# A change to a kernel

A Trainium2 kernel in raw Bass. Each change is traced through the code before it is run; then its result is given, and at the end why.

## The inputs

From the reference program:

~~~python
D_MODEL = 1024
BATCH = 1
SEQ = 128
DEPTH = 4
DEC_BATCH = 1
DEC_SEQ = 256
PAST_LEN = 128
GRID_W = 64
N_MIXERS = 3
N_HEADS = 16
N_KV_HEADS = 4
HEAD_DIM = 64
Q_PER_KV = N_HEADS // N_KV_HEADS
QKV_DIM = (N_HEADS + 2 * N_KV_HEADS) * HEAD_DIM
WINDOW = 128
BLOCK = 128
ROPE_THETA = 10000.0
MLA_HEADS = 16
MLA_Q_LORA = 384
MLA_KV_LORA = 256
MLA_NOPE = 64
MLA_ROPE = 32
MLA_V = 64
N_EXPERTS = 16
N_GROUPS = 4
EXPERTS_PER_GROUP = N_EXPERTS // N_GROUPS
TOP_K = 2
D_EXPERT = 256
EPS = 1e-6
N_LAYERS_A = (DEPTH + 2) // 3
N_LAYERS_B = (DEPTH + 1) // 3
N_LAYERS_C = DEPTH // 3
kernel_name = 'hybrid_dit_prefix_denoise_step'
~~~

The reference program's inputs, by name, type and shape:

~~~text
x_prompt: float32 [1, 128, 1024]
x_sample: float32 [1, 256, 1024]
cache_swa_k: float32 [1, 2, 128, 4, 64]
cache_swa_v: float32 [1, 2, 128, 4, 64]
cache_qkn_k: float32 [1, 1, 128, 4, 64]
cache_qkn_v: float32 [1, 1, 128, 4, 64]
cache_mla_ckv: float32 [1, 1, 128, 256]
cache_mla_kpe: float32 [1, 1, 128, 32]
c: float32 [1, 1024]
c_ctx: float32 [1024]
w_mod: float32 [4, 1024, 6144]
b_mod: float32 [4, 6144]
norm_mix: float32 [4, 1024]
norm_ffn: float32 [4, 1024]
swa_wqkv: float32 [2, 1024, 1536]
swa_wo: float32 [2, 1024, 1024]
swa_sink: float32 [2, 16]
qkn_wqkv: float32 [1, 1024, 1536]
qkn_wo: float32 [1, 1024, 1024]
qkn_qnorm: float32 [1, 64]
qkn_knorm: float32 [1, 64]
mla_wdq: float32 [1, 1024, 384]
mla_qnorm: float32 [1, 384]
mla_wuq: float32 [1, 384, 1536]
mla_wdkv: float32 [1, 1024, 288]
mla_kvnorm: float32 [1, 256]
mla_wukv: float32 [1, 256, 2048]
mla_wo: float32 [1, 1024, 1024]
w_router: float32 [1024, 16]
router_bias: float32 [16]
moe_w_gate: float32 [4, 16, 1024, 256]
moe_w_up: float32 [4, 16, 1024, 256]
moe_w_down: float32 [4, 16, 256, 1024]
final_norm: float32 [1024]
~~~

## The kernel

This version passes the check below. Parts that the changes do not touch are left out, as marked.

~~~python
from contextlib import ExitStack
import numpy as np
import concourse.bass as bass
from concourse import mybir
F32 = mybir.dt.float32
U32 = mybir.dt.uint32
ALU = mybir.AluOpType
ACT = mybir.ActivationFunctionType
AX = mybir.AxisListType
P = 128
D = 1024
KC = D // P
DEPTH = 4
KINDS = [0, 1, 2, 0]
STACK = [0, 0, 0, 1]
NB = 3
COND = [0, 1, 1]
NT = NB * P
H, G, DH = 16, 4, 64
E, DE = 16, 256
UC = 256
# ... lines 22 to 24 left out
WIDE, NARROW = 3 * TILE, 2 * TILE
SIZES = [WIDE] * (2 * FIXED) + [NARROW] * (E - 2 * FIXED)
# ... lines 27 to 32 stand in the diff
SLOT_ROWS = SLOTS + E * FURTHER
VC = 704
QKV_ORDER = (4, 0, 1, 2, 3, 5)
# ... lines 36 to 42 left out
def host_constants():
# ... lines 44 to 49 left out
        both = np.stack([np.cos(ang), np.sin(ang)], axis=1).astype(np.float32)
        return both.reshape(2, P, d).transpose(1, 0, 2)
    r, c = np.arange(P)[:, None], np.arange(P)[None, :]
    masks = np.stack([np.where(c <= r, 0.0, NEG), np.where(c >= r, 0.0, NEG)], axis=1)
# ... lines 54 to 60 stand in the diff
                                      np.where(r + P * np.arange(PASSES)[None] < FURTHER,
                                               r + P * np.arange(PASSES)[None], BIG)], axis=1))
    return {k: np.ascontiguousarray(v, dtype=np.float32) for k, v in out.items()}
def mixer_units(L):
    if KINDS[L] < 2:
        return [("qkv", u) for u in QKV_ORDER] + [("wo", u) for u in range(4)]
    return ([("dq", 0), ("dq", 1), ("dkv", 0), ("dkv", 1)] + [("uq", u) for u in range(3)]
            + [("ukv", u) for u in range(2)] + [("wo", u) for u in range(4)])
# ... lines 69 to 79 stand in the diff
        at += n
    assert at == 16
# ... lines 82 to 85 left out
def opening(L):
    steps = []
    for b in range(NB):
        steps += [("norm", b)] + [("unit", u) for u in projections(L)[2 * b:2 * b + 2]]
    return steps
def opened_units(L):
    return mixer_units(L)[:len(projections(L))]
def layer_units(L):
    mods, opened = mod_units(L), opened_units(L)
    units = list(mods["first"]) + [(name, L, u) for name, u in opened]
    for key in opened:
# ... lines 97 to 120 left out
        for key in units:
# ... lines 122 to 125 left out
    for L in range(DEPTH):
        mods, opened = mod_units(L), opened_units(L)
# ... lines 128 to 153 left out
        take(key, min(range(R), key=lambda s: free_at[s]))
# ... lines 155 to 157 left out
    for L in range(DEPTH):
        for key in layer_units(L):
            take_main(key)
        free_at[8:13] = [ends["heads", L]] * 5
        for key in moe_units(L):
# ... lines 163 to 172 left out
def plan_jobs():
# ... lines 174 to 180 stand in the diff
                order += [(("norm", 2 * L, at, half), alt[half]) for half in range(2)]
            else:
                order += [((part, L, at, 0), alt[n % 2])]
# ... lines 184 to 209 left out
    jobs, count = {}, {"v": 0, "a": 0, "p": 0, "w": 0}
    for n, (key, eng) in enumerate(order):
        count[eng] += 1
        jobs[key] = (n, eng, count[eng])
    by_index = [jobs[key] for key, _ in order]
    return jobs, by_index
def build(nc, A):
    ring_place = plan_ring()
    jobs, job_at = plan_jobs()
    ctx = ExitStack()
    with ctx:
        def sb(name, shape):
            return ctx.enter_context(nc.sbuf_tensor(name, shape, F32))
        def sem(name):
            return ctx.enter_context(nc.semaphore(name))
        ring = sb("ring", [P, R, KC * UC])
        x = sb("x", [P, NB, D])
        xn = sb("xn", [P, NB, D])
        hT = sb("hT", [P, KC, NT])
        work = sb("work", [P, NB * 1536 + 8 * NT])
        V = sb("V", [P, 4, D])
        pp = sb("pp", [P, 2, 2, 896])
        kT = sb("kT", [P, 4, 4 * P])
        gbc = sb("gbc", [P, 2, 2, D])
        kc = sb("kc", [P, 4, 2, DH])
        ident = sb("ident", [P, P])
# ... lines 236 to 238 left out
        first = sb("first", [P, 20])
# ... lines 240 to 242 left out
        m_in = sb("m_in", [32, 2, P])
        gT = sb("gT", [P, 67])
        modc = sb("modc", [P, 4, KC, 2])
# ... lines 246 to 252 stand in the diff
        small = sb("small", [P, 128])
# ... lines 254 to 259 left out
        before = sb("before", [P, P])
# ... lines 261 to 272 left out
        wk = sb("wk", [P, 2, NB])
        row_f = sb("row_f", [P, 2, NB])
# ... lines 275 to 280 stand in the diff
        over = ctx.enter_context(nc.sbuf_tensor("over", [1, 2 * DEPTH + 3], U32))
        ov_f = sb("ov_f", [P, 4])
# ... lines 283 to 296 stand in the diff
        qlT = hT[:, 0:3, :]
        ckvT = hT[:, 3:6, :].rearrange("p a n -> p (a n)")[:, 0:1024].rearrange("p (c n) -> p c n", c=2)
        oT = xn[:, :, :].rearrange("p a n -> p (a n)").rearrange("p (k n) -> p k n", k=KC)
# ... lines 300 to 305 left out
        scaled = ([xn[:, b, :] for b in range(NB)],
                  [kT[:, :, :].rearrange("p a n -> p (a n)")[:, b * D:(b + 1) * D] for b in range(2)] + [squares[:, 2304:2304 + D]])
        sil = squares[:, 0:512].rearrange("p (s n) -> p s n", s=2)
        act_sb = squares[:, 512:1024].rearrange("p (s n) -> p s n", s=2)
# ... lines 310 to 316 stand in the diff
            "p (a b e) -> p a b e", a=12, b=NB)
        bank = [ctx.enter_context(nc.psum_tensor(f"bank{i}", [P, 512], F32)) for i in range(8)]
# ... lines 319 to 326 stand in the diff
        raw_silu, raw_ready, mod_ready, mod_full = (sem(s) for s in
            ("raw_silu", "raw_ready", "mod_ready", "mod_full"))
        sumsq, rstd_ready, xn_ready, wo_mul, x_mixed, x_moe_v = (sem(s) for s in
            ("sumsq", "rstd_ready", "xn_ready", "wo_mul", "x_mixed", "x_moe_v"))
        head_sq, head_ms, head_rstd, roped_v, qk_ready = (sem(s) for s in
            ("head_sq", "head_ms", "head_rstd", "roped_v", "qk_ready"))
        max_ready, probs, pt_full, pt_a, pt_v, o_full, o_ready, esink_done, rden_ready, r_full, r_copied = (sem(s) for s in
# ... lines 334 to 336 left out
        freed = {"v": freed_v, "a": freed_a, "p": probs, "w": wo_mul}
        (gates_ready, au_full, sil_full, act_full, acT_full, acT_ready, y_full, y_a, y_v, ys_free) = (sem(s) for s in
            ("gates_ready", "au_full", "sil_full", "act_full", "acT_full", "acT_ready", "y_full", "y_a", "y_v",
             "ys_free"))
        rows_ready, wk_ready, over_ready, h_out, xT_full, xT_a, xT_v, zero_set, zeroed, held_ready = (sem(s) for s in
            ("rows_ready", "wk_ready", "over_ready", "h_out", "xT_full", "xT_a", "xT_v", "zero_set",
             "zeroed", "held_ready"))
        g_in, y_out = [sem("g_in0"), sem("g_in1")], [sem("y_out0"), sem("y_out1")]
        (ov_idx_ready, ov_g_in, ov_xT_full, ov_xT_ready, ov_w_in, ov_au_full, ov_sil,
         ov_act, ov_acT_full, ov_acT_ready, ov_y_full, ov_y, ov_y_out) = (sem(s) for s in
# ... lines 347 to 352 stand in the diff
            n = jobs[key][0]
            if n >= 4:
                _, eng, cnt = job_at[n - 4]
                pe.wait_ge(freed[eng], cnt)
        def wait_bank_full(eng, key):
            eng.wait_ge(bank_full, jobs[key][0] + 1)
        def wait_evacuated(eng, *keys):
            for name in "va":
                cnt = [jobs[k][2] for k in keys if jobs[k][1] == name]
                if cnt:
                    eng.wait_ge(freed[name], max(cnt))
# ... lines 364 to 392 left out
        SW = {0: 0, 3: 1}
# ... lines 394 to 409 left out
        def dest(key):
# ... lines 411 to 438 left out
            if key[0] == "hrow":
# ... lines 440 to 452 stand in the diff
                if after is not None:
                    after(gone)
        def turned(odd, half):
            return pp[:, 1, odd, :].rearrange("p (a n) -> p a n", n=P)[:, half:7:2, :]
        def turn_act(act, n, slot):
            act.wait_ge(acT_full, n + 1)
            nc.scalar.copy(actT[:, slot], bank[2][:, 0:2 * P].rearrange("p (c n) -> p c n", c=2)).then_inc(acT_ready, 1)
# ... lines 460 to 467 left out
        def _(sp):
            def fill(key, src, dst_cols, shape):
                slot, before = ring_place[key]
# ... lines 471 to 544 left out
        def _(pool):
            chain = [0]
            def link(ins):
                chain[0] += 1
                ins.then_inc(p_chain, 1)
                pool.wait_ge(p_chain, chain[0])
# ... lines 551 to 567 left out
            def load_columns(L, s):
# ... lines 569 to 573 left out
                pool.dma_start(m_in[:, s, :], src).then_inc(mod_cols_in, 16)
# ... lines 575 to 578 left out
            pool.sem_inc(ys_free, 2)
            pool.sem_inc(ov_done, 1)
# ... lines 581 to 587 stand in the diff
            def norm_power(n, b):
# ... lines 589 to 591 left out
            for L in range(DEPTH):
# ... lines 593 to 640 left out
                if L == 0:
                    pool.wait_ge(zeroed, 16 * BLOCKS)
                for b in range(NB):
                    for k in range(2):
                        nc.gpsimd.indirect_dma_start(h_slots, rows_at(row_of[:, k, b:b + 1]), xn[:, b, :], None,
                                                     bounds_check=last_slot, oob_is_err=False).then_inc(h_out, 16)
                pool.wait_ge(h_out, 96 * (L + 1))
                def block_in(blk):
# ... lines 649 to 666 stand in the diff
                    if blk > 0:
# ... lines 668 to 674 stand in the diff
                    nc.gpsimd.indirect_dma_start(xg[:, 0, :], None, h_slots, rows_at(ov_idx[:, 0:1]),
                                                 bounds_check=last_slot, oob_is_err=False).then_inc(ov_g_in, 16)
                    pool.wait_ge(ov_y, n + 1)
                    pool.sem_inc(ov_issued, 1)
                    nc.gpsimd.indirect_dma_start(y_beyond, rows_at(ov_idx[:, 1:2]), ys[:, 0, :], None,
                                                 bounds_check=last_beyond, oob_is_err=False).then_inc(ov_y_out, 16)
                    pool.wait_ge(ov_y_out, (n + 1) * 16)
# ... lines 682 to 697 stand in the diff
                pool.wait_ge(xn_ready, 3 * 2 * DEPTH + b + 1)
                dst = A["y_prompt"][0] if b == 0 else A["y_sample"][0, (b - 1) * P:b * P, :]
                pool.dma_start(dst, xn[:, b, :]).then_inc(out_done, 16)
            pool.wait_ge(out_done, 48)
            pool.wait_ge(states, 32 * DEPTH)
        @block.scalar
        def _(act):
            chain = [0]
            def link(ins):
                chain[0] += 1
                ins.then_inc(a_chain, 1)
                act.wait_ge(a_chain, chain[0])
            def free(ins):
                ins.then_inc(freed_a, 1)
# ... lines 712 to 718 left out
            def norm_in(n, b):
                if n == 0:
                    act.wait_ge(x_in, 32)
                elif n % 2:
                    act.wait_ge(x_mixed, 12 * (n // 2) + 4 * b + 4)
                else:
                    act.wait_ge(x_moe_v, 3 * (n // 2 - 1) + b + 1)
                nc.scalar.activation(scaled[n % 2][b], x[:, b, :], ACT.Square,
                                     accum_out=small[:, b:b + 1]).then_inc(sumsq, 1)
# ... lines 728 to 736 left out
            def mods_out(units):
                for key in mods_done(units):
                    at = mod_at(key[1], key[2])
                    act.wait_ge(mod_full, at + 1)
                    pass_on(act, key)
                    if at >= 2:
                        act.wait_ge(mod_stored[at % 2], 16 * (at // 2))
                    nc.scalar.copy(m_out[:, at % 2, :], bank[6 + at % 2][:, 0:UC]).then_inc(mod_copied, 1)
                    act.wait_ge(mod_copied, at + 1)
                    act.dma_start(m_all[at].rearrange("t r n -> (t r) n"), m_out[:, at % 2, :])\
                       .then_inc(mod_stored[at % 2], 16)
# ... lines 748 to 761 left out
            act.sem_inc(acT_ready, 1)
            act.sem_inc(y_a, 1)
            act.sem_inc(xT_a, 1)
            act.sem_inc(ov_y_full, 1)
            act.wait_ge(cond_in, 16 * 7)
            nc.scalar.activation(raw[0:16, 0:P], raw[0:16, 0:P], ACT.Silu).then_inc(raw_silu, 1)
            mods_out([("mod", 0, 0, 3), ("mod", 0, 1, 3)])
            for L in range(DEPTH):
# ... lines 770 to 784 stand in the diff
                        if kind == 1 and u < 5:
                            wait_evacuated(act, *[("qkv", L, u, b) for b in range(NB)])
# ... lines 787 to 791 left out
                else:
                    evacuate(*[("lat", L, u, b) for u in range(4) for b in (1, 2)])
                    wait_evacuated(act, *[("lat", L, u, b) for u in range(4) for b in range(NB)])
                    for b in range(NB):
                        nc.scalar.activation(squares[:, 448 * b:448 * b + 384], ql[:, b, :], ACT.Square, scale=384 ** -0.5,
                                             accum_out=small[:, 8 + b:9 + b])
                        last = nc.scalar.activation(kT[:, b, 0:256], ckv[:, b, 0:256], ACT.Square,
# ... lines 799 to 893 left out
                for blk in range(BLOCKS):
# ... lines 895 to 899 left out
                    act.wait_ge(act_full, n + 1)
                    nc.scalar.activation(sil[:, slot, :], bank[slot][:, 0:DE], ACT.Silu).then_inc(sil_full, 1)
                    if blk < BLOCKS - 1:
# ... lines 903 to 908 stand in the diff
                    act.wait_ge(ov_au_full, n + 1)
                    nc.scalar.activation(sil[:, 0, :], bank[0][:, 0:DE], ACT.Silu).then_inc(ov_sil, 1)
                    act.wait_ge(ov_acT_full, n + 1)
# ... lines 912 to 920 stand in the diff
        def _(dve):
            V_ = nc.vector
            chain = [0]
            def link(ins):
                chain[0] += 1
                ins.then_inc(v_chain, 1)
                dve.wait_ge(v_chain, chain[0])
            def free(ins):
                ins.then_inc(freed_v, 1)
# ... lines 930 to 940 left out
            def norm_out(n, b):
                s, c, key = n % 2, COND[b], ("norm", n, b, 0)
                wait_bank_full(dve, key)
                for k in range(4):
# ... lines 945 to 956 stand in the diff
                wait_bank_full(dve, key)
                src = job_bank(key)[:, 0:n]
                free(V_.tensor_copy(dst, src.rearrange("p (c k) -> p c k", c=2) if n == 16 else src))
            dve.wait_ge(const_in, 16 * 18)
            for w in range(2):
                V_.tensor_scalar(sink[:, w, 1, :], sink[:, w, 0, :], -1.0, None, ALU.mult)
            dve.sem_inc(act_full, 2)
            dve.sem_inc(y_v, 1)
            dve.sem_inc(xT_v, 1)
            link(V_.memset(over_f[:, :], 0.0))
# ... lines 967 to 977 stand in the diff
                dve.wait_ge(mod_ready, 2 * L + s + 1)
# ... lines 979 to 1050 left out
            def slot_rows(L, picks):
# ... lines 1052 to 1054 left out
                dve.wait_ge(freed_v, jobs[key][2])
# ... lines 1056 to 1060 left out
                V_.tensor_tensor(rt[:, 6], picks[0], rt[:, 10], ALU.mult)
                link(V_.tensor_tensor(rt[:, 7], picks[1], rt[:, 10], ALU.mult))
# ... lines 1063 to 1075 stand in the diff
                link(V_.tensor_tensor(rt[:, 7], picks[1], s_, ALU.mult))
                link(V_.tensor_reduce(wk[:, :, :], rt[:, 6:8], AX.X, ALU.add))
# ... lines 1078 to 1096 left out
            for L in range(DEPTH):
# ... lines 1098 to 1100 left out
                if L == 0:
                    mod_columns(0, 0)
                for n, (what, at) in enumerate(opening(L)):
# ... lines 1104 to 1114 stand in the diff
                        heads = 4 if u < 4 else 8
                        dve.wait_ge(head_sq, i + 1)
                        V_.tensor_reduce(small[:, 8:8 + NB * heads], sq.rearrange("p b (h d) -> p (b h) d", d=DH),
                                         AX.X, ALU.add).then_inc(head_ms, 1)
# ... lines 1119 to 1262 left out
                def second_half(blk):
# ... lines 1264 to 1268 left out
                    V_.tensor_copy(ys[:, blk % 2, 512:1024], bank[5][:, :]).then_inc(y_v, 1)
                turned_rows(BLOCKS * L, 0)
                for blk in range(BLOCKS):
                    n, slot = BLOCKS * L + blk, blk % 2
                    dve.wait_ge(sil_full, n + 1)
                    V_.tensor_tensor(act_sb[:, slot, :], bank[slot][:, DE:2 * DE], sil[:, slot, :],
                                     ALU.mult).then_inc(act_full, 1)
                    if blk < BLOCKS - 1:
# ... lines 1277 to 1285 stand in the diff
                                     ALU.add).then_inc(ov_chain, 1)
# ... lines 1287 to 1290 left out
                    V_.tensor_scalar(ov_f[:, 1:2], ov_f[:, 1:2], float(SLOTS), erest[:, bass.ds(e, 1)], ALU.add,
                                     ALU.add).then_inc(ov_chain, 1)
# ... lines 1293 to 1301 left out
                    for half in range(2):
                        last = V_.tensor_copy(xT[:, 0, 4 * half:4 * half + 4, :],
                                              bank[6 + half][:, :].rearrange("p (k n) -> p k n", k=4))
                    last.then_inc(ov_xT_ready, 1)
# ... lines 1306 to 1308 left out
                    dve.wait_ge(ov_y_full, n + 2)
# ... lines 1310 to 1325 stand in the diff
                ins.then_inc(bank_full, 1)
            def wait_unit(key):
                slot, before = ring_place[key]
                pe.wait_ge(slot_full[slot], 16 * (before + 1))
            def mm(out, lhsT, rhs, start, stop):
                return pe.matmul(out, lhsT, rhs, start=start, stop=stop)
# ... lines 1332 to 1349 left out
            def mods(units):
                for key in units:
                    mod_unit(key)
# ... lines 1353 to 1366 left out
            def mod_columns(L, s):
                key = ("modc", L, s)
                wait_bank_free(pe, key)
                pe.wait_ge(mod_cols_in, 16 * (2 * L + s + 1))
                done(pe.transpose(job_bank(key)[:, 0:32], m_in[:, s, :], ident[0:32, 0:32]))
# ... lines 1372 to 1381 left out
            def turned_norm(n, *blocks):
                wait_evacuated(pe, *[("norm", n, b, half) for b in blocks for half in range(2)])
            for L in range(DEPTH):
                kind = KINDS[L]
# ... lines 1386 to 1396 stand in the diff
                        project(("qkv", L, at, 0), ("qkv", L, at), hT, KC, UC)
# ... lines 1398 to 1496 left out
                def spread_rden(j):
# ... lines 1498 to 1501 left out
                    for b in range(NB):
                        for odd in range(2):
# ... lines 1504 to 1509 stand in the diff
                    pe.wait_ge(roped_v, ROPED[L])
                    pe.wait_ge(cache_in, 16 * (3, 6, 0, 11)[L])
                    wait_evacuated(pe, *[("qkv", L, u, b) for u in range(6) for b in range(NB)])
# ... lines 1513 to 1679 left out
                def gather_rows(n):
# ... lines 1681 to 1684 left out
                    for k in range(KC):
                        for b in range(NB):
# ... lines 1687 to 1692 stand in the diff
                    block_gate_up(blk)
                    if blk < BLOCKS - 1:
# ... lines 1695 to 1709 stand in the diff
                        ins = pe.transpose(bank[6 + k // 4][:, k % 4 * P:(k % 4 + 1) * P],
                                           xg[:, 0, k * P:(k + 1) * P], ident[:, :])
# ... lines 1712 to 1714 left out
                    gate_up(xT[:, 0], bank[0], ov_w).then_inc(ov_au_full, 1)
                    pe.wait_ge(ov_act, n + 1)
                    turn_gated(act_sb[:, 0, :]).then_inc(ov_acT_full, 1)
                    pe.wait_ge(ov_acT_ready, n + 1)
                    down(actT[:, 0], ov_w[2]).then_inc(ov_y_full, 1)
                further_passes(pe, L, step)
def launch_io():
    ins = ["x_prompt", "x_sample", "cache_swa_k", "cache_swa_v", "cache_qkn_k", "cache_qkn_v", "cache_mla_ckv",
           "cache_mla_kpe", "c", "c_ctx", "w_mod", "b_mod", "norm_mix", "norm_ffn", "swa_wqkv", "swa_wo", "swa_sink",
           "qkn_wqkv", "qkn_wo", "qkn_qnorm", "qkn_knorm", "mla_wdq", "mla_qnorm", "mla_wuq", "mla_wdkv",
# ... lines 1725 to 1730 left out
def kernel(**inputs):
# ... lines 1732 to 1735 left out
    arrays, A = {}, {}
    given = {n: np.ascontiguousarray(inputs[n]) for n in names}
    given.update(host_constants())
    for name, a in given.items():
        arrays[f"in_{name}"] = a
        A[name] = nc.dram_tensor(f"in_{name}", a.shape, mybir.dt.from_np(a.dtype), kind="ExternalInput").ap()
    for name, shape in outs.items():
        A[name] = nc.dram_tensor(f"out_{name}", shape, F32, kind="ExternalOutput").ap()
# ... lines 1744 to 1746 left out
~~~

## The check

Each version is built for the chip and then run in the instruction-level simulator with its race detector on. The run must end, and the outputs must be finite and agree with the reference within bounds. A version can fail by a data race, a semaphore race, a deadlock, NaN or inf, wrong values, a read of memory that it has not written, or a refusal by the build. The simulator fills memory that was never written with NaN and refuses most reads of bytes that still belong to an earlier tile.

## Change 1, to the kernel above

~~~diff
--- before.py
+++ after.py
@@ -27,6 +27,8 @@
 STARTS = [sum(SIZES[:i]) for i in range(E)]
 SLOTS = sum(SIZES)
 BLOCKS = SLOTS // P
+LATE = 2
+STORED = BLOCKS - LATE
 FURTHER = NT - NARROW
 PASSES = -(-FURTHER // P)
 STEPS = PASSES * E
@@ -54,7 +56,7 @@
     first = np.tile(np.concatenate([np.arange(16, 0, -1), np.arange(4, 0, -1)])[None], (P, 1))
     out = dict(ident=np.eye(P), masks=masks.reshape(P, 2 * P), rope64=rope(64).reshape(P, 128),
                rope32=rope(32).reshape(P, 64), first=first,
-               before=r < c, slot_no=np.tile(np.arange(P)[None], (P, 1)), quarters=r % 32 == np.arange(E)[None],
+               before=r < c, slot_no=np.tile(np.arange(LATE * P)[None], (P, 1)), quarters=r % 32 == np.arange(E)[None],
                ebase=np.tile(np.array(STARTS)[None], (P, 1)), ecap=np.tile(np.array(SIZES)[None], (P, 1)),
                erest=np.tile(FURTHER * np.arange(E)[None], (P, 1)),
                beyond=np.concatenate([r + P * np.arange(PASSES)[None],
@@ -69,11 +71,11 @@
 def mod_units(L):
     late = [("mod", L, v, q) for v in range(2, 6) for q in range(4)]
     early = [("mod", L + 1, v, q) for v in range(2) for q in range(4)] if L < DEPTH - 1 else []
-    first = 0 if L == 0 else 8
+    first = 0 if L == 0 else 2
     if KINDS[L] < 2:
-        counts = [(("qkv", u), n) for u, n in zip(QKV_ORDER, (2, 2, 3, 3, 3, 3) if L == 0 else (2, 2, 2, 2, 0, 0))]
+        counts = [(("qkv", u), n) for u, n in zip(QKV_ORDER, (2, 2, 3, 3, 3, 3) if L == 0 else (3, 3, 2, 2, 2, 2))]
     else:
-        counts = [(("dkv", 1), 4), (("uq", 0), 2), (("uq", 1), 2), (("uq", 2), 0), (("ukv", 0), 0), (("ukv", 1), 0)]
+        counts = [(("dkv", 1), 4), (("uq", 0), 2), (("uq", 1), 2), (("uq", 2), 2), (("ukv", 0), 2), (("ukv", 1), 2)]
     units, at = {"first": late[:first]}, first
     for key, n in counts:
         units[key] = late[at:at + n]
@@ -174,7 +176,8 @@
     order = [("cond", "v"), ("gains", "v")]
     alt = "va"
     for L in range(DEPTH):
-        order += [(("modc", L, 0), "v")]
+        if L == 0:
+            order += [(("modc", L, 0), "v")]
         part = "qkv" if KINDS[L] < 2 else "lat"
         for n, (what, at) in enumerate(opening(L)):
             if what == "norm":
@@ -246,7 +249,7 @@
         amul = sb("amul", [P, 2, KC, 2])
         wr = sb("wr", [P, KC, 32])
         quarters = sb("quarters", [P, E])
-        slot_no = sb("slot_no", [P, P])
+        slot_no = sb("slot_no", [P, LATE * P])
         rbias = sb("rbias", [P, E])
         gains = sb("gains", [P, 2, DH])
         kvg = sb("kvg", [P, MLA_KV])
@@ -275,6 +278,8 @@
         beyond_f = sb("beyond_f", [P, 2, NB])
         row_of = ctx.enter_context(nc.sbuf_tensor("row_of", [P, 2, NB], U32))
         beyond_of = ctx.enter_context(nc.sbuf_tensor("beyond_of", [P, 2, NB], U32))
+        wk_early = sb("wk_early", [P, 2, NB])
+        row_late = sb("row_late", [P, 2, NB])
         wsum = sb("wsum", [P, NB])
         load = sb("load", [P, E])
         over_f = sb("over_f", [1, 2 * DEPTH + 3])
@@ -283,14 +288,18 @@
         ov_idx = ctx.enter_context(nc.sbuf_tensor("ov_idx", [P, 2], U32))
         m_all = nc.dram_tensor("m_all", [DEPTH * 6, 4, 32, UC], F32).ap()
         h_slots = nc.dram_tensor("h_slots", [SLOT_ROWS, D], F32).ap()
-        y_slots = nc.dram_tensor("y_slots", [SLOTS, D], F32).ap()
+        y_slots = nc.dram_tensor("y_slots", [STORED * P, D], F32).ap()
         y_beyond = nc.dram_tensor("y_beyond", [E * FURTHER, D], F32).ap()
         qkv = work[:, 0:NB * 1536].rearrange("p (b n) -> p b n", b=NB)
         qT = work[:, NB * 1536:].rearrange("p (k n) -> p k n", k=8)
         raw = xn[:, 0, 0:2 * P]
         Vw = V[:, :, :].rearrange("p a n -> p (a n)")
-        xw = xn[:, :, :].rearrange("p a n -> p (a n)")
-        y_sum, y_second = V[:, 0:NB, :], xn[:, :, :]
+        y_first = [gbc[:, 0, b, :] for b in range(2)] + [work[:, 3 * KC * UC:3 * KC * UC + D]]
+        y_sum = [xn[:, b, :] for b in range(NB)]
+        late = [xn[:, k, 0:NB * LATE * P].rearrange("p (b n) -> p b n", b=NB) for k in range(2)]
+        lateT = hT[:, :, :].rearrange("p a n -> p (a n)")[:, 2 * D:2 * D + NB * LATE * P].rearrange(
+            "p (i n) -> p i n", n=P)
+        COMB = [(0, 1), (2, 3), (4, 5)]
         xg = hT[:, :, :].rearrange("p a n -> p (a n)")[:, 0:2 * D].rearrange("p (s n) -> p s n", s=2)
         ys = kT[:, :, :].rearrange("p a n -> p (a n)").rearrange("p (s n) -> p s n", s=2)
         ql = xn[:, 0:2, :].rearrange("p a n -> p (a n)")[:, 0:NB * MLA_Q].rearrange("p (b n) -> p b n", b=NB)
@@ -310,7 +319,10 @@
         actT = squares[:, 1024:1536].rearrange("p (s c n) -> p s c n", s=2, c=2)
         xT = squares[:, 1536:3584].rearrange("p (s k n) -> p s k n", s=2, k=KC)
         ov_w = [Vw[:, 0:2048].rearrange("p (k n) -> p k n", k=KC), Vw[:, 2048:4096].rearrange("p (k n) -> p k n", k=KC),
-                xw[:, 0:2048].rearrange("p (k n) -> p k n", k=2)]
+                work[:, 0:2048].rearrange("p (k n) -> p k n", k=2)]
+        ov_kept = [xn[:, 0, :], gbc[:, 0, 0, :]]
+        ov_first = [V[:, b, :] for b in range(NB)]
+        ov_second = [work[:, 3072 + b * D:3072 + (b + 1) * D] for b in range(NB)]
         zeros = kT[:, :, :].rearrange("p a n -> p (a n)")[:, 0:D]
         first_of = kT[:, :, :].rearrange("p a n -> p (a n)")[:, D:D + NB * P].rearrange("p (b n) -> p b n", b=NB)
         rt = kT[:, :, :].rearrange("p a n -> p (a n)")[:, 0:12 * NB * E].rearrange(
@@ -319,8 +331,8 @@
         slot_full = [sem(f"slot_full{s}") for s in range(13)]
         slot_used = [sem(f"slot_used{s}") for s in range(13)]
         bank_full, freed_v, freed_a = sem("bank_full"), sem("freed_v"), sem("freed_a")
-        const_in, cond_in, x_in, cache_in, y_scaled, out_done = (sem(s) for s in
-            ("const_in", "cond_in", "x_in", "cache_in", "y_scaled", "out_done"))
+        const_in, cond_in, x_in, cache_in, cols_ready, out_done = (sem(s) for s in
+            ("const_in", "cond_in", "x_in", "cache_in", "cols_ready", "out_done"))
         gate_in, y_in = [sem("gate_in0"), sem("gate_in1")], [sem(f"y_in{b}") for b in range(NB)]
         mod_stored, mod_copied, mod_cols_in = [sem("mod_stored0"), sem("mod_stored1")], sem("mod_copied"), sem("mod_cols_in")
         v_chain, a_chain, p_chain = sem("v_chain"), sem("a_chain"), sem("p_chain")
@@ -347,6 +359,9 @@
             ("ov_idx_ready", "ov_g_in", "ov_xT_full", "ov_xT_ready", "ov_w_in",
              "ov_au_full", "ov_sil", "ov_act", "ov_acT_full", "ov_acT_ready", "ov_y_full", "ov_y", "ov_y_out"))
         ov_chain, ov_done, ov_issued, ov_picked = sem("ov_chain"), sem("ov_done"), sem("ov_issued"), sem("ov_picked")
+        ov_sum, mixed, ov_kept_done, ov_restored = sem("ov_sum"), sem("mixed"), sem("ov_kept_done"), sem("ov_restored")
+        late_ready, late_turned, lateT_ready, cols_turned, comb_full, comb_used = (sem(s) for s in
+            ("late_ready", "late_turned", "lateT_ready", "cols_turned", "comb_full", "comb_used"))
         def job_bank(key):
             return bank[jobs[key][0] % 4]
         def wait_bank_free(pe, key):
@@ -440,13 +455,15 @@
                 rows = xn[:, key[2], :].rearrange("p (k c j) -> p c j k", k=KC, c=KC)
                 return rows[:, 4 * key[3]:4 * key[3] + 4], ps[:, :].rearrange("p (c j k) -> p c j k", c=4, k=KC)
             raise KeyError(key)
-        def further_passes(eng, L, step, after=None, blocks=None):
+        def further_passes(eng, L, step, after=None, blocks=None, ahead=None):
             eng.wait_ge(over_ready, L + 1)
             flag = eng.value_load(over[0:1, L:L + 1], min_val=0, max_val=1)
             with eng.If(flag > 0):
                 if blocks is not None:
                     eng.wait_ge(y_full, blocks)
                 gone = eng.value_load(over[0:1, DEPTH + L:DEPTH + L + 1], min_val=0, max_val=STEPS * (DEPTH - 1))
+                if ahead is not None:
+                    ahead(gone)
                 with eng.Fori(0, PASSES) as q:
                     with eng.Fori(0, E) as e:
                         step(eng.snap(gone + q * E + e), q, e)
@@ -581,7 +598,7 @@
             pool.wait_ge(cond_in, 16 * 7)
             pool.dma_start(x[:, 0, :], A["x_prompt"][0]).then_inc(x_in, 16)
             pool.dma_start(x[:, 1:3, :], A["x_sample"][0].rearrange("(b p) d -> p b d", p=P)).then_inc(x_in, 16)
-            last_slot, last_base = pool.to_reg(SLOT_ROWS - 1), pool.to_reg(SLOTS - 1)
+            last_slot, last_stored = pool.to_reg(SLOT_ROWS - 1), pool.to_reg(STORED * P - 1)
             last_beyond = pool.to_reg(E * FURTHER - 1)
             def rows_at(ap):
                 return bass.IndirectOffsetOnAxis(ap=ap, axis=0)
@@ -649,18 +666,21 @@
                     if blk > 2:
                         pool.wait_ge(xT_full, BLOCKS * L + blk - 1)
                     pool.dma_start(xg[:, blk % 2, :], h_slots[blk * P:(blk + 1) * P, :]).then_inc(g_in[blk % 2], 16)
+                def stored_at(blk):
+                    return 16 * (STORED // 2 * L + blk // 2 + 1)
                 def block_out(blk):
                     pool.wait_ge(y_a, BLOCKS * L + blk + 2)
                     pool.wait_ge(y_v, BLOCKS * L + blk + 2)
                     pool.dma_start(y_slots[blk * P:(blk + 1) * P, :], ys[:, blk % 2, :]).then_inc(y_out[blk % 2], 16)
                 def stored(blk):
-                    pool.wait_ge(y_out[blk % 2], 16 * (BLOCKS // 2 * L + blk // 2 + 1))
+                    pool.wait_ge(y_out[blk % 2], stored_at(blk))
                     pool.sem_inc(ys_free, 1)
                 block_in(1)
-                if L == DEPTH - 1:
-                    pool.dma_start(gbc[:, 0, 0, :], A["final_norm"].partition_broadcast(P)).then_inc(x_in, 16)
                 block_in(2)
-                for blk in range(BLOCKS):
+                if L > 0:
+                    pool.wait_ge(comb_full, 6 * L)
+                    pool.sem_inc(ys_free, LATE)
+                for blk in range(STORED):
                     if blk + 3 < BLOCKS:
                         block_in(blk + 3)
                     block_out(blk)
@@ -668,7 +688,12 @@
                         stored(blk - 1)
                     if blk == 2 and L < DEPTH - 1:
                         load_columns(L + 1, 0)
-                stored(BLOCKS - 1)
+                stored(STORED - 1)
+                pool.wait_ge(late_turned, 2 * (L + 1))
+                for b in range(NB):
+                    for k, dst in enumerate((y_first, y_sum)):
+                        nc.gpsimd.indirect_dma_start(dst[b], None, y_slots, rows_at(row_of[:, k, b:b + 1]),
+                                                     bounds_check=last_stored, oob_is_err=False).then_inc(y_in[b], 16)
                 def step(n, q, e):
                     pool.wait_ge(ov_idx_ready, n + 1)
                     pool.sem_inc(ov_issued, 1)
@@ -682,16 +707,14 @@
                     pool.sem_inc(ov_done, 1)
                 def picked_beyond(gone):
                     for b in range(NB):
-                        for k, dst in enumerate((y_sum, y_second)):
-                            nc.gpsimd.indirect_dma_start(dst[:, b, :], None, y_beyond, rows_at(beyond_of[:, k, b:b + 1]),
+                        for k, dst in enumerate((ov_first, ov_second)):
+                            nc.gpsimd.indirect_dma_start(dst[b], None, y_beyond, rows_at(beyond_of[:, k, b:b + 1]),
                                                          bounds_check=last_beyond,
                                                          oob_is_err=False).then_inc(ov_picked, 16)
                     pool.wait_ge(ov_picked, pool.snap(gone * 2 + 96))
                 further_passes(pool, L, step, picked_beyond)
-                for b in range(NB):
-                    for k, dst in enumerate((y_sum, y_second)):
-                        nc.gpsimd.indirect_dma_start(dst[:, b, :], None, y_slots, rows_at(row_of[:, k, b:b + 1]),
-                                                     bounds_check=last_base, oob_is_err=False).then_inc(y_in[b], 16)
+            pool.wait_ge(comb_used, 3 * DEPTH - 1)
+            pool.dma_start(gbc[:, 0, 0, :], A["final_norm"].partition_broadcast(P)).then_inc(x_in, 16)
             for b in range(NB):
                 norm_power(2 * DEPTH, b)
             for b in range(NB):
@@ -770,15 +793,16 @@
                 kind, s, mods = KINDS[L], STACK[L], mod_units(L)
                 part = "qkv" if kind < 2 else "lat"
                 norm_in(2 * L, 0)
-                mods_out(mods["first"])
-                norm_in(2 * L, 1)
-                for what, at in opening(L):
+                for n, (what, at) in enumerate(opening(L)):
                     if what == "unit":
                         evacuate((part, L, at, 0))
+                        if n == 1:
+                            norm_in(2 * L, 2)
                         continue
                     norm_out(2 * L, at)
                     if at == 0:
-                        norm_in(2 * L, 2)
+                        mods_out(mods["first"])
+                        norm_in(2 * L, 1)
                 if kind < 2:
                     for i, u in enumerate(QKV_ORDER):
                         evacuate(*[("qkv", L, u, b) for b in (1, 2)])
@@ -903,6 +927,12 @@
                         turned_rows(n + 1, 1 - slot)
                     if blk > 0:
                         first_half(blk - 1)
+                    if blk in (4, 5):
+                        i = 4 * (blk - 4)
+                        w = min(4, NB * LATE - i)
+                        act.wait_ge(late_turned, 2 * L + blk - 3)
+                        nc.scalar.copy(lateT[:, i:i + w, :], bank[3][:, 0:w * P].rearrange("p (i n) -> p i n", n=P))\
+                            .then_inc(lateT_ready, 1)
                     turn_act(act, n, slot)
                 first_half(BLOCKS - 1)
                 def step(n, q, e):
@@ -912,9 +942,7 @@
                     nc.scalar.copy(actT[:, 0], bank[2][:, 0:2 * P].rearrange("p (c n) -> p c n", c=2))\
                         .then_inc(ov_acT_ready, 1)
                 further_passes(act, L, step)
-                for b in range(NB):
-                    act.wait_ge(y_in[b], 32 * (L + 1))
-                    nc.scalar.mul(y_sum[:, b, :], y_sum[:, b, :], wk[:, 0, b:b + 1]).then_inc(y_scaled, 1)
+                act.wait_ge(mixed, L + 1)
             for b in range(NB):
                 norm_in(2 * DEPTH, b)
         @block.vector
@@ -945,12 +973,24 @@
                     ins = V_.tensor_scalar(hT[:, k, b * P:(b + 1) * P], job_bank(key)[:, k * P:(k + 1) * P],
                                            amul[:, s, k, c:c + 1], modc[:, 2 * s, k, c:c + 1], ALU.mult, ALU.add)
                 free(ins)
-            def combine(L, b):
-                dve.wait_ge(y_scaled, 3 * L + b + 1)
-                link(V_.scalar_tensor_tensor(out=y_sum[:, b, :], in0=y_second[:, b, :], scalar=wk[:, 1, b:b + 1],
-                                             in1=y_sum[:, b, :], op0=ALU.mult, op1=ALU.add))
-                link(V_.tensor_tensor(y_sum[:, b, :], y_sum[:, b, :], gbc[:, 1, COND[b], :], ALU.mult))
-                V_.tensor_tensor(x[:, b, :], x[:, b, :], y_sum[:, b, :], ALU.add).then_inc(x_moe_v, 1)
+            def gather_up(L, b):
+                dve.wait_ge(y_in[b], 32 * (L + 1))
+                for half in range(2):
+                    cols = slice(half * 512, (half + 1) * 512)
+                    dve.wait_ge(comb_full, 6 * L + 2 * b + half + 1)
+                    link(V_.scalar_tensor_tensor(out=y_first[b][:, cols], in0=y_first[b][:, cols],
+                                                 scalar=wk_early[:, 0, b:b + 1], in1=bank[COMB[b][half]][:, :],
+                                                 op0=ALU.mult, op1=ALU.add))
+                    ins = V_.scalar_tensor_tensor(out=y_sum[b][:, cols], in0=y_sum[b][:, cols],
+                                                  scalar=wk_early[:, 1, b:b + 1], in1=y_first[b][:, cols],
+                                                  op0=ALU.mult, op1=ALU.add)
+                    if half == 0:
+                        link(ins)
+                ins.then_inc(comb_used, 1)
+                dve.wait_ge(comb_used, 3 * L + b + 1)
+            def add_gated(L, b):
+                link(V_.tensor_tensor(y_sum[b], y_sum[b], gbc[:, 1, COND[b], :], ALU.mult))
+                V_.tensor_tensor(x[:, b, :], x[:, b, :], y_sum[b], ALU.add).then_inc(x_moe_v, 1)
             V_.memset(wr[:, :, E:32], 0.0).then_inc(wr_ready, 1)
             link(V_.memset(condT[:, :, :], 0.0))
             for key, dst, n in (("cond", condT[:, :, 0:2].rearrange("p k c -> p c k"), 16), ("gains", gT[:, :], 67)):
@@ -967,11 +1007,17 @@
             V_.tensor_copy(start_of[:, 0:FIXED], ebase[:, 0:FIXED])
             link(V_.tensor_copy(cap_of[:, 0:FIXED], ecap[:, 0:FIXED]))
             def mod_columns(L, s):
-                key = ("modc", L, s)
-                wait_bank_full(dve, key)
-                free(V_.tensor_copy(modc[:, 2 * s:2 * s + 2].rearrange("p v (t h) c -> p (v t) h c", h=2),
-                                    job_bank(key)[:, 0:32].rearrange("p (a c h) -> p a h c", c=2, h=2)))
-                dve.wait_ge(freed_v, jobs[key][2])
+                cols = modc[:, 2 * s:2 * s + 2].rearrange("p v (t h) c -> p (v t) h c", h=2)
+                if s == 0 and L > 0:
+                    dve.wait_ge(cols_turned, L)
+                    V_.tensor_copy(cols, bank[3][:, 256:288].rearrange("p (a c h) -> p a h c", c=2, h=2))\
+                        .then_inc(cols_ready, 1)
+                    dve.wait_ge(cols_ready, L)
+                else:
+                    key = ("modc", L, s)
+                    wait_bank_full(dve, key)
+                    free(V_.tensor_copy(cols, job_bank(key)[:, 0:32].rearrange("p (a c h) -> p a h c", c=2, h=2)))
+                    dve.wait_ge(freed_v, jobs[key][2])
                 g = gT[:, 32 * s + 8 * L:32 * s + 8 * L + 8].unsqueeze(2).to_broadcast([P, KC, 2])
                 V_.scalar_tensor_tensor(out=amul[:, s], in0=modc[:, 2 * s + 1], scalar=1.0, in1=g,
                                         op0=ALU.add, op1=ALU.mult).then_inc(mod_ready, 1)
@@ -1063,13 +1109,24 @@
                 link(V_.tensor_reduce(row_f[:, :, :], rt[:, 6:8], AX.X, ALU.add))
                 V_.tensor_copy(row_of[:, :, :], row_f[:, :, :]).then_inc(rows_ready, 1)
                 for b in range(NB):
-                    last = V_.tensor_scalar(first_of[:, b, :], slot_no[:, :], row_f[:, 0, b:b + 1], None, ALU.is_equal)
+                    last = V_.tensor_scalar(first_of[:, b, :], slot_no[:, 0:P], row_f[:, 0, b:b + 1], None, ALU.is_equal)
                 link(last)
                 for b in range(NB):
-                    last = V_.scalar_tensor_tensor(out=first_of[:, b, :], in0=slot_no[:, :],
+                    last = V_.scalar_tensor_tensor(out=first_of[:, b, :], in0=slot_no[:, 0:P],
                                                    scalar=row_f[:, 1, b:b + 1], in1=first_of[:, b, :],
                                                    op0=ALU.is_equal, op1=ALU.add)
                 last.then_inc(first_ready, 1)
+            def late_rows(L):
+                V_.scalar_tensor_tensor(out=wk_early[:, :, :], in0=row_f[:, :, :], scalar=STORED * P - 0.5,
+                                        in1=wk[:, :, :], op0=ALU.is_lt, op1=ALU.mult)
+                link(V_.tensor_scalar(row_late[:, :, :], row_f[:, :, :], float(-STORED * P), None, ALU.add))
+                dve.wait_ge(h_out, 96 * (L + 1))
+                for b in range(NB):
+                    for k in range(2):
+                        last = V_.tensor_scalar(late[k][:, b, :], slot_no[:, :], row_late[:, k, b:b + 1],
+                                                wk[:, k, b:b + 1], ALU.is_equal, ALU.mult)
+                link(last)
+                V_.tensor_tensor(late[0], late[0], late[1], ALU.add).then_inc(late_ready, 1)
             def pick_weights(L, picks):
                 s_ = rt[:, 0]
                 V_.tensor_tensor(rt[:, 6], picks[0], s_, ALU.mult)
@@ -1104,11 +1161,14 @@
                     if what == "norm":
                         norm_out(2 * L, at)
                         if at == 0 and L > 0:
-                            combine(L - 1, 2)
+                            add_gated(L - 1, 1)
                     elif mine((part, L, at, 0), "v"):
                         evacuate((part, L, at, 0))
                     if what == "unit" and n % 3 == 1 and n < 6:
                         norm_scale(2 * L, n // 3 + 1)
+                    if n == 1 and L > 0:
+                        gather_up(L - 1, 2)
+                        add_gated(L - 1, 2)
                 if kind < 2:
                     def normalise(i, u):
                         hv, sq = unit_heads(u)
@@ -1277,9 +1337,14 @@
                         turned_rows(n + 1, 1 - slot)
                     if blk > 0:
                         second_half(blk - 1)
+                    if blk == 2:
+                        late_rows(L)
+                    if blk == 6 and L < DEPTH - 1:
+                        mod_columns(L + 1, 0)
                 second_half(BLOCKS - 1)
-                if L < DEPTH - 1:
-                    mod_columns(L + 1, 0)
+                gather_up(L, 0)
+                dve.wait_ge(gate_in[1], 32 * (L + 1))
+                add_gated(L, 0)
                 def step(n, q, e):
                     dve.wait_ge(ov_done, n + 1)
                     V_.tensor_scalar(ov_f[:, 0:1], load[:, bass.ds(e, 1)], -1.0, None,
@@ -1310,16 +1375,52 @@
                     for half in range(2):
                         last = V_.tensor_copy(ys[:, 0, half * 512:(half + 1) * 512], bank[4 + half][:, :])
                     last.then_inc(ov_y, 1)
-                further_passes(dve, L, step)
-                dve.wait_ge(gate_in[1], 32 * (L + 1))
-                for b in range(2):
-                    combine(L, b)
-            combine(DEPTH - 1, 2)
-            dve.wait_ge(x_in, 48)
-            for b in range(NB):
+                def save(gone):
+                    dve.wait_ge(comb_full, 6 * (L + 1))
+                    for b in (1, 2):
+                        for half in range(2):
+                            cols = slice(half * 512, (half + 1) * 512)
+                            last = V_.tensor_copy(ov_kept[b - 1][:, cols], bank[COMB[b][half]][:, :])
+                    last.then_inc(ov_sum, 3)
+                    dve.wait_ge(ov_sum, dve.snap(gone + 3))
+                    dve.sem_inc(ov_kept_done, 1)
+                def add_beyond(gone):
+                    dve.wait_ge(ov_picked, dve.snap(gone * 2 + 96))
+                    V_.scalar_tensor_tensor(out=row_late[:, :, :], in0=row_f[:, :, :], scalar=SLOTS - 0.5,
+                                            in1=wk[:, :, :], op0=ALU.is_gt, op1=ALU.mult).then_inc(ov_sum, 3)
+                    dve.wait_ge(ov_sum, dve.snap(gone + 6))
+                    for b in range(NB):
+                        y, gate = ov_first[b], gbc[:, 1, COND[b], :]
+                        V_.tensor_scalar(y, y, row_late[:, 0, b:b + 1], None, ALU.mult).then_inc(ov_sum, 3)
+                        dve.wait_ge(ov_sum, dve.snap(gone + 12 * b + 9))
+                        V_.scalar_tensor_tensor(out=y, in0=ov_second[b], scalar=row_late[:, 1, b:b + 1], in1=y,
+                                                op0=ALU.mult, op1=ALU.add).then_inc(ov_sum, 3)
+                        dve.wait_ge(ov_sum, dve.snap(gone + 12 * b + 12))
+                        V_.tensor_tensor(y, y, gate, ALU.mult).then_inc(ov_sum, 3)
+                        dve.wait_ge(ov_sum, dve.snap(gone + 12 * b + 15))
+                        V_.tensor_tensor(x[:, b, :], x[:, b, :], y, ALU.add).then_inc(ov_sum, 3)
+                        dve.wait_ge(ov_sum, dve.snap(gone + 12 * b + 18))
+                    for b in (1, 2):
+                        for half in range(2):
+                            cols = slice(half * 512, (half + 1) * 512)
+                            last = V_.tensor_copy(bank[COMB[b][half]][:, :], ov_kept[b - 1][:, cols])
+                    last.then_inc(ov_sum, STEPS - 42)
+                    dve.wait_ge(ov_sum, dve.snap(gone + STEPS))
+                    dve.sem_inc(ov_restored, 1)
+                further_passes(dve, L, step, add_beyond, ahead=save)
+                dve.sem_inc(mixed, 1)
+                gather_up(L, 1)
+            def final(b):
                 dve.wait_ge(rstd_ready, 3 * 2 * DEPTH + b + 1)
                 V_.scalar_tensor_tensor(out=xn[:, b, :], in0=x[:, b, :], scalar=small[:, 4 + b:5 + b],
                                         in1=gbc[:, 0, 0, :], op0=ALU.mult, op1=ALU.mult).then_inc(xn_ready, 1)
+            add_gated(DEPTH - 1, 1)
+            dve.wait_ge(x_in, 48)
+            final(0)
+            gather_up(DEPTH - 1, 2)
+            add_gated(DEPTH - 1, 2)
+            for b in (1, 2):
+                final(b)
         @block.tensor
         def _(pe):
             def done(ins):
@@ -1386,11 +1487,11 @@
                 if L == 0:
                     mod_columns(0, 0)
                 mod_of = mod_units(L)
-                mods(mod_of["first"])
                 for what, at in opening(L):
                     if what == "norm":
                         norm_turn(2 * L, at)
                         if at == 0:
+                            mods(mod_of["first"])
                             turned_norm(2 * L, 0)
                     elif kind < 2:
                         wait_unit(("qkv", L, at))
@@ -1504,6 +1605,8 @@
                             ins = mm(bank[7][odd * DH:(odd + 1) * DH, b * P:(b + 1) * P],
                                      rden[:, 2 * j + odd, b:b + 1].to_broadcast([P, DH]), ident[:, :], True, True)
                     ins.then_inc(r_full, 1)
+                if L > 0:
+                    pe.wait_ge(comb_used, 3 * L)
                 if kind < 2:
                     if kind == 1:
                         pe.wait_ge(qk_ready, 5)
@@ -1687,6 +1790,34 @@
                             ins = mm(bank[6 + k // 4][:, k % 4 * P:(k % 4 + 1) * P], xn[:, b, k * P:(k + 1) * P],
                                      first_of[:, b, :], b == 0, b == NB - 1)
                     ins.then_inc(xT_full, 1)
+                def turn_late(i):
+                    if i == 0:
+                        pe.wait_ge(late_ready, L + 1)
+                        n = max(n for n in range(jobs["rank", L][0] + 1) if n % 4 == 3)
+                        pe.wait_ge(freed[job_at[n][1]], job_at[n][2])
+                    pe.wait_ge(lateT_ready, 2 * L + i // 4)
+                    for m in range(i, min(i + 4, NB * LATE)):
+                        b, at = m // LATE, m % LATE * P
+                        ins = pe.transpose(bank[3][:, (m - i) * P:(m - i + 1) * P], late[0][:, b, at:at + P], ident[:, :])
+                    ins.then_inc(late_turned, 1)
+                def turn_columns():
+                    pe.wait_ge(mod_cols_in, 16 * (2 * (L + 1) + 1))
+                    pe.wait_ge(lateT_ready, 2 * (L + 1))
+                    pe.transpose(bank[3][:, 256:288], m_in[:, 0, :], ident[0:32, 0:32]).then_inc(cols_turned, 1)
+                def add_late(b):
+                    if b == 0:
+                        pe.wait_ge(lateT_ready, 2 * (L + 1))
+                        pe.wait_ge(cols_ready, min(L + 1, DEPTH - 1))
+                        pe.wait_ge(act_full, BLOCKS * (L + 1) + 2)
+                        pe.wait_ge(acT_ready, BLOCKS * (L + 1) + 1)
+                    for half in range(2):
+                        for j in range(LATE):
+                            n = BLOCKS * (L + 1) - LATE + j
+                            pe.wait_ge(y_a, n + 2)
+                            pe.wait_ge(y_v, n + 2)
+                            ins = mm(bank[COMB[b][half]][:, :], lateT[:, b * LATE + j, :],
+                                     ys[:, n % 2, half * 512:(half + 1) * 512], j == 0, j == LATE - 1)
+                        ins.then_inc(comb_full, 1)
                 gather_rows(BLOCKS * L)
                 for blk in range(BLOCKS):
                     n, slot = BLOCKS * L + blk, blk % 2
@@ -1695,15 +1826,18 @@
                         turn_rows(n + 1, 1 - slot, loaded(blk + 1))
                     if blk > 0:
                         block_down(blk - 1)
+                    if blk == 4:
+                        turn_late(0)
+                    if blk == 5:
+                        turn_late(4)
+                    if blk == 6 and L < DEPTH - 1:
+                        turn_columns()
                     pe.wait_ge(act_full, n + 3)
                     pe.wait_ge(acT_ready, n + 1)
                     turn_gated(act_sb[:, slot, :]).then_inc(acT_full, 1)
                 block_down(BLOCKS - 1)
-                pe.wait_ge(y_a, BLOCKS * (L + 1) + 1)
-                pe.wait_ge(y_v, BLOCKS * (L + 1) + 1)
-                if L < DEPTH - 1:
-                    mod_columns(L + 1, 0)
-                    wait_evacuated(pe, ("modc", L + 1, 0))
+                for b in range(NB):
+                    add_late(b)
                 def step(n, q, e):
                     pe.wait_ge(ov_g_in, (n + 1) * 16)
                     for k in range(KC):
~~~

### Trace

**1. Inventory.**
- Constants: `LATE = 2`, `STORED = BLOCKS - LATE`; `slot_no` widens to 256 columns.
- `mod_units`: for L>0, `first` goes from 8 units to 2 and the counts grow.
- `plan_jobs`: only layer 0 keeps a `modc, L, 0` job.
- Buffers: new `wk_early`, `row_late`; `y_slots` shrinks; `y_first`, `y_sum`, `late`, `lateT`, `ov_kept`, `ov_first`, `ov_second` are views of gbc, work, xn, hT, V; `ov_w[2]` moves to work.
- Semaphores: ten new ones, and `y_scaled` becomes `cols_ready`.
- `further_passes` gains `ahead`.
- Pool: fewer stores, early gathers, later final_norm load.
- ACT: opening reordered, `lateT` copies, wait on `mixed`.
- DVE: `gather_up`, `add_gated`, `late_rows`, `save`, `add_beyond`, `final`.
- PE: `turn_late`, `turn_columns`, `add_late` on banks 0-5, wait on `comb_used`.

**2. Counts of mod units.** Kinds 0 and 1, L>0: 2+3+3+2+2+2+2 = 16. MLA: 2+4+2+2+2+2+2 = 16. Layer 0: 2+2+3+3+3+3 = 16. `assert at == 16` holds. The late units keep their order. The gate units (v=2) now finish after the first qkv unit, earlier than in layer 0, where they finish after the second.

**3. Are the views disjoint and in range?** hT has 3072 columns: `xg` takes 0:2048 and `lateT` takes 2048:2816. work has 4608+3072 = 7680: `ov_w[2]` is 0:2048, `ov_second` 3072:6144, `y_first[2]` 6144:7168. `late[k]` uses 768 of 1024 columns in xn[:,0] and xn[:,1]. All fit. The SBUF tensors hold 560 bytes more per partition; the total cannot be formed from the printed lines.

**4. ys_free.** It starts at 2. Each layer adds STORED, and the next layer's start adds LATE after `comb_full >= 6*L`, so the total entering layer L is 2+BLOCKS*L, as before. The last two ys buffers are released only when the matmuls of all six combination groups are complete. `stored_at` uses `STORED // 2`, right for even STORED. The old `BLOCKS // 2` already needed BLOCKS even, so STORED is even too.

**5. Late matrix.** `late_rows` overwrites xn. Could the scatter or the first block's gather matmuls still read it? `dve.wait_ge(h_out, 96 * (L + 1))` covers the scatter. DVE passed `turned_rows(BLOCKS * L, 0)`, fed by PE's `xT_full`, for the matmuls. Each `late[k][:, b, :]` is [P,256], matching `slot_no`. Transposed piece m = 2b+j is [slot, token], so the matmul yields tokens by features, the weighted sum. The pieces are indexed `b * LATE + j` on both sides.

**6. Bank 3, blocks 4 to 6.** PE `turn_late(0)` waits for the last job with n%4 == 3 to be freed, then `late_turned` = 2L+1. ACT at blk 4 copies four pieces, `lateT_ready` = 2L+1. `turn_late(4)` at blk 5 waits for that value before rewriting. ACT then copies two, value 2L+2. `turn_columns` waits for 2(L+1). DVE reads columns 256:288 and raises `cols_ready`. `add_late` waits for `min(L+1, 3)`: 1, 2, 3, 3, and layer 3 makes no columns. Each engine's wait in a block concerns work the other issues earlier or in that block ahead of its own `turn_gated`, so no cycle shows.

**7. Do columns arrive by blk 6?** Pool issues `load_columns(L + 1, 0)` after block_out(2), and block 4's ys write already needs stored(2), which follows. PE has passed that point by blk 6. It waits for 16*(2(L+1)+1), the right count.

**8. Banks 0-5 in `add_late`.** act_full starts at 2, so `BLOCKS*(L+1)+2` means all gate products have read banks 0 and 1. acT_ready starts at 1, and its wait clears bank 2. The j=1 waits reach y_a, y_v >= BLOCKS*(L+1)+1, so banks 4 and 5 are evacuated before b=2 starts them. Each bank's group begins with start at j=0 and no other group is open there.

**9. Who stops the next layer's jobs from hitting banks 2 and 3?** ACT's `mixed` is raised before `gather_up(L, 1)`, so ACT alone gives no protection. PE's norm turn needs the scaled rows, announced by `xn_ready`. The printed `final` raises it on DVE and `norm_scale` calls sit in the DVE stream. The call for b=0 is in left-out lines, but DVE reaches the next layer only after `gather_up(L, 1)`. Banks 4 and 5 stay live until `gather_up(L-1, 2)` at n==1; the opening uses job banks 0-3 and mod banks 6-7, and PE then waits for `comb_used >= 3*L`.

**10. Gathers with skipped rows.** Out-of-bounds rows keep old bytes, multiplied by a zero `wk_early`. Would they be NaN? gbc[:,0] held the mixing gates, work[6144:7168] is in qT, and xn held normalised rows or `late`, all written in layer 0. Zero times finite is zero. `late_turned >= 2*(L+1)` orders the gather after PE's reads. DVE's reads of late[1] precede `late_ready`.

**11. Next gate load into gbc[:,0].** Could it overwrite `y_first[0..1]` or `ov_kept[1]`? Gate rows need all v=2 units of the next layer. With `mods(mod_of["first"])` moved behind `norm_turn(2L, 0)`, they come after `xn_ready` and therefore after `gather_up(L, 1)`. gbc[:,1] needs v=5, the last four units, computed long after n==1 on PE. The load's own wait is in left-out lines.

**12. Opening deadlock?** DVE n==0 evacuates, then add_gated(L-1,1) frees ACT norm_in(2L,1), which follows ACT's first mods. DVE n==1 runs norm_scale(2L,1), then gather_up and add_gated for b=2, freeing ACT norm_in(2L,2), placed after its n==1 evacuation. No loop. xn[:,2] is squared into only after its sum is used.

**13. Overflow path.** Were TILE 32, NARROW would be 64, FURTHER 320, PASSES 3, STEPS 48; TILE is left out, but a final increment of `STEPS - 42` fits. The counts run 3, 6, then 12 per b up to 42, then STEPS, matching `gone + 12*b + 18` at b=2. `save` waits for `comb_full` 6(L+1) and copies banks 2-5. PE's steps reuse 0, 2, 4, 5, 6, 7 only after data derived from DVE's later `ov_idx_ready`. gbc[:,0,0] is already consumed by block 0. `add_beyond` changes x[:,0] after `x_moe_v` fired, but ACT waits for `mixed`. ov_first in V is filled after every step's store finished. The Trainium skill ("Key Constraints") speaks of compute increments of 1; the page gives no refusal for 3, which leaves a small doubt.

**14. The tail.** Pool waits for comb_used 11, given by gather_up(3,1), then loads final_norm. final(0) needs x_in 48 and rstd 25, both independent of b=2. ACT norm_in(8,2) waits for x_moe_v 12, after final(0). It ends.

**15. Weighing.** No fault was met. The riskiest access is the long-lived sum in banks 2-5 across the layer boundary. It is closed by DVE order before `xn_ready` and by `pe.wait_ge(comb_used, 3 * L)`. Left-out guards of cache and gate loads remain the main doubt. The forecast is a pass.

Verdict before the run: it passes the check (chance of passing: 77 in 100).

### Result

The version passed the check.

## Why change 1 passed

A near version failed with a data race:

~~~text
PsumBankConflict: PSUM bank conflict (core 0): Activation READ(bank3) and the earlier PE WRITE(bank3) both use PSUM bank 3, partitions 0-31, and nothing orders them: the earlier instruction is PE instruction #1334 and engine Activation is only synchronized with PE instructions through #1333.
Prior Instruction I-9796 :  PE Matmult wait:S[mod_cols_in]>=48 out=[dt.float32@bank3_set+256:[[512, 128], [1, 32]]] in=[dt.float32@ident_set:[[128, 32], [1, 32]], dt.float32@m_in_set:[[256, 32], [1, 128]]] start_tensor_calc=True stop_tensor_calc=True is_transpose=True tile_size=(32, 128) tile_position=(0, 0)  update:S[cols_turned]++1
[cut]
~~~

From that version to this one (the hunks that bear on the fault; 8 others are left out):

~~~diff
--- before.py
+++ after.py
@@ -1343,5 +1340,5 @@
                     if blk == 2:
                         late_rows(L)
-                    if blk == 5 and L < DEPTH - 1:
+                    if blk == 6 and L < DEPTH - 1:
                         mod_columns(L + 1, 0)
                 second_half(BLOCKS - 1)
@@ -1799,4 +1803,5 @@
                 def turn_columns():
                     pe.wait_ge(mod_cols_in, 16 * (2 * (L + 1) + 1))
+                    pe.wait_ge(lateT_ready, 2 * (L + 1))
                     pe.transpose(bank[3][:, 256:288], m_in[:, 0, :], ident[0:32, 0:32]).then_inc(cols_turned, 1)
                 def add_late(b):
@@ -1826,6 +1831,6 @@
                     if blk == 5:
                         turn_late(4)
-                        if L < DEPTH - 1:
-                            turn_columns()
+                    if blk == 6 and L < DEPTH - 1:
+                        turn_columns()
                     pe.wait_ge(act_full, n + 3)
                     pe.wait_ge(acT_ready, n + 1)
~~~

The easiest place to break is PSUM bank 3 in blocks 5 and 6. `turn_late(4)` writes columns 0:256, ACT copies them into `lateT`, and `turn_columns` writes `bank[3][:, 256:288]`. The columns are disjoint, but the bank and partitions are shared. The rule, from the PSUM page and the message alike, is that two engines must be ordered per bank and quadrant, not per address.

This version has `pe.wait_ge(lateT_ready, 2 * (L + 1))` before the transpose. ACT raises `lateT_ready` on its copies, two per layer, so both have completed. DVE reads the columns after `cols_turned`, which is therefore also after ACT's reads. `add_late` then waits for `cols_ready` before bank 3 takes a sum.

The near version called `turn_columns()` directly after `turn_late(4)` at block 5, without that wait. Its message shows `wait:S[mod_cols_in]>=48`, which is 16*(2*1+1), so L = 0. The write is PE #1334, and ACT is synchronized only through #1333, likely the last late transpose, which carries `late_turned`. ACT's read, likely the `lateT` copy, had nothing ordering it against #1334.

Moving both calls to block 6 keeps PE from waiting on that copy inside block 5; the added wait orders the pair, and so does the `acT_ready` wait of `block_down(5)`, which comes ahead of `turn_columns` in block 6.

On a chip. No chip run of this version is shown, and a pass in the simulator leaves that open.

The trace in hindsight. The forecast was right. Step 6 decided it: it follows bank 3 and names the `lateT_ready` value 2(L+1) before `turn_columns`. Step 15 ranks another access, the sums held in banks 2-5, as riskier.

Step 2 is false for layer 2: "The gate units (v=2) now finish after the first qkv unit". That layer is MLA and has no qkv unit; its four gate units are done with `("dkv", 1)`, 2+4 = 6 units in. The totals of 16 stand.

Step 13 assumed TILE 32, a guess, and steps 9 and 11 leaned on left-out lines. The pass settles that the build accepts increments of 3. All of them stand in the overflow branch, and whether that branch was executed is not shown.

To carry over. When a transpose or matmul is placed in unused columns of a PSUM bank, check that it waits for the completion of every other engine's read of that bank on the same partitions, even where the columns are disjoint.
